# Two-layer network with three attention branches and a product-key expert layer

A Trainium2 kernel in raw Bass, and a series of changes to it. Each change is traced through the code, then its result is given.

The kernel runs two layers over 256 tokens held as two 128-row tiles. Each layer streams weight chunks into three `raw` buffers, splits them into high and low float32r parts on ACT and DVE, and multiplies them on PE into three rotating PSUM banks. The MLA, stick-breaking and forgetting attention branches then run as six units of branch and query tile, followed by gates, output projections and an expert layer whose one-hot masks come from Pool and DVE. The engines are ordered only by semaphores that count upward across layers. `had(name)` gives the count that a semaphore holds when a layer begins, and a wait on a `PER_LAYER` semaphore adds the layer's own progress to it.

## The inputs

The reference program's inputs, by name, type and shape:

~~~text
x: float32 [1, 256, 1024]
positions: int32 [1, 256]
norm1_g: float32 [2, 1024]
w_in: float32 [2, 1024, 5413]
mla_q_norm_g: float32 [2, 256]
w_uq: float32 [2, 256, 576]
mla_kv_norm_g: float32 [2, 128]
w_ukv: float32 [2, 128, 768]
fox_b_f: float32 [2, 5]
w_o_mla: float32 [2, 384, 1024]
w_o_sb: float32 [2, 320, 1024]
w_o_fox: float32 [2, 320, 1024]
b_gate: float32 [2, 3072]
w_out: float32 [2, 1024, 1024]
norm2_g: float32 [2, 1024]
peer_w_q: float32 [2, 1024, 2048]
peer_sub_keys: float32 [2, 2, 128, 128]
peer_u: float32 [2, 16384, 1024]
peer_v: float32 [2, 16384, 1024]
final_norm_g: float32 [1024]
~~~

## The kernel

This version passes the check below. Parts that the changes do not touch are left out, as marked.

~~~python
from contextlib import ExitStack
import numpy as np
import concourse.bass as bass
from concourse import mybir
F32 = mybir.dt.float32
F32R = mybir.dt.float32r
I32 = mybir.dt.int32
U32 = mybir.dt.uint32
ALU = mybir.AluOpType
ACT = mybir.ActivationFunctionType
AX = mybir.AxisListType
P = 128
D = 1024
KD = D // P
SEQ = 256
NT = SEQ // P
DEPTH = 2
CHUNK = 64
HD = 64
EPS = 1e-6
NEG = -1e30
LOWEST = -3.0e38
MH, MNOPE, MROPE, MV = 6, 64, 32, 64
MQK = MNOPE + MROPE
QL, KVL = 256, 128
SH, FH = 5, 5
PH, NK, HALF, TOPK = 8, 128, 128, 16
NEXP = NK * NK
W3 = SH * HD
GATES0 = QL + KVL + MROPE + 6 * W3 + FH
NG = 3 * D // P
SCALE_A = float(MQK) ** -0.5
SCALE_H = float(HD) ** -0.5
INV_SQRT2PI = float(1.0 / (2.0 * np.pi))
PI_IN = 3.1415925
TWO_PI = (6.28125, 0.0019350051879882812, 3.019915981956753e-07)
C_ID, C_IOTA, C_START, C_DSTART, C_I16, C_FREQ, C_END = 0, 128, 256, 272, 288, 304, 320
M_MLA, M_FOX, M_STRICT, M_TRIU, M_END = 0, 256, 512, 768, 1024
B_OF = [TOPK // (a + 1) for a in range(TOPK)]
STARTS = [sum(B_OF[:a]) for a in range(TOPK)]
NCAND = sum(B_OF)
SEGMENTS = [(0, 1, 16), (1, 1, 8), (2, 1, 5), (3, 1, 4), (4, 1, 3), (5, 3, 2), (8, 8, 1)]
JOBS = (
# ... lines 44 to 55 left out
NJ = len(JOBS)
J_GATE = [j for j, x in enumerate(JOBS) if x[0] == "gate"]
J_WO = J_GATE[-1] + 1
J_WOUT = J_WO + 6
J_WQ = J_WOUT + 4
SLOT = max(x[3] * x[4] for x in JOBS)
NRAW = 3
def groups_of(j):
    name, _, _, w, _, _, tokens = JOBS[j]
    if tokens:
        n = w // 2 if w > 512 or name == "uq" else w
        return [(tt, c, n) for tt in range(NT) for c in range(0, w, n)]
    return [(None, c, min(P, w - c)) for c in range(0, w, P)]
GROUPS = [groups_of(j) for j in range(NJ)]
FIRST = [sum(len(g) for g in GROUPS[:j]) for j in range(NJ + 1)]
NBANK = 3
HEADS = (MH, SH, FH)
UNITS = [(br, qt) for br in range(3) for qt in range(NT)]
def pt_batches(u):
    br, qt = UNITS[u]
    blocks = [(h, kt) for h in range(HEADS[br]) for kt in range(qt + 1)]
    return [blocks[n:n + 4] for n in range(0, len(blocks), 4)]
PT0 = [sum(len(pt_batches(v)) for v in range(u)) for u in range(len(UNITS) + 1)]
def g1(l, k): return l * KD + k
def g2(l, k): return (DEPTH + l) * KD + k
def gb(l, n): return 2 * DEPTH * KD + l * NG + n
def gq(l, k): return 2 * DEPTH * KD + DEPTH * NG + 2 * l + k
def gkv(l): return 2 * DEPTH * KD + DEPTH * NG + 2 * DEPTH + l
NVEC = gkv(DEPTH)
NU = len(UNITS)
PER_LAYER = {
    "masks": 16, "keys": 16,
    "whi": NJ, "wlo": NJ,
    "pj": FIRST[NJ],
    "ss": 2 * NT, "ms": 2, "rt": 2, "xn": 2,
    "xT": KD, "hhi": 2 * KD, "hlo": 2 * KD,
    "cms": 2, "crt": 1, "cn": 1, "cT": 1, "chi": 3, "clo": 3,
    "rope": 1, "mT": 6, "mTc": 6,
    "score": NU, "sfree": NU, "kz": 2,
    "ab": 2, "sb_w": 2, "ex": 2,
    "pmax": 4, "pexp": 4,
    "probs": NU, "pt": PT0[NU], "ptc": PT0[NU], "pv": NU,
    "ohi": NU, "olo": NU,
    "fz": 1, "fe": 2, "lf": 1, "cum": 1, "cumc": 1,
    "sig": 3, "yacc": KD, "yhi": KD, "ylo": KD,
    "keyT": 1, "keyTc": 1, "sc": 8, "scc": NT,
    "ge": NT, "gexp": NT, "slot": NT, "slotT": NT, "slotTc": NT,
    "oh1": SEQ // 4, "oh2": SEQ // 4, "k2": SEQ // 4, "g": SEQ // 4, "gc": SEQ // 4,
    "ut": NK, "uhi": NK, "ulo": NK, "s": NK, "gelu": NK,
    "w": NK, "wsp": NK, "wl": NK, "vhi": NK, "vlo": NK, "v": NK, "xnew": 4,
}
def build(nc, t_in, out):
    ctx = ExitStack()
    base = -(-nc.sbuf_base // 64) * 64
    def at(name, shape, off, dt=F32):
        return nc.alloc_sbuf_tensor_at(name, shape, dt, offset=base + off)
    def sem(name):
        return ctx.enter_context(nc.semaphore(name))
    with ctx:
# ... lines 115 to 119 left out
        trig = at("trig", [P, NT, 2, 16], 26208)
        st = at("st", [P, 104], 26464)
        ident = cst[:, C_ID:C_ID + P]
        iota = cst[:, C_IOTA:C_IOTA + P]
        ssq, msq, rms, rstd = (st[:, 8 * n:8 * n + 4] for n in range(4))
        mx, nmx, esum, rsum, ntot = (st[:, 32 + 6 * n:38 + 6 * n] for n in range(5))
        lf = st[:, 62:72].rearrange("p (t h) -> p t h", t=NT)
        nlf = st[:, 72:82].rearrange("p (t h) -> p t h", t=NT)
        cumq = st[:, 82:92].rearrange("p (t h) -> p t h", t=NT)
        bf = st[:, 92:92 + DEPTH * FH].rearrange("p (l h) -> p l h", l=DEPTH)
        S0 = 26880
        u_raw = [at(f"u_raw{i}", [P, D], S0 + 4096 * i) for i in range(2)]
        v_raw = [at(f"v_raw{i}", [P, D], S0 + 8192 + 4096 * i) for i in range(2)]
        u_hi = [at(f"u_hi{i}", [P, D], S0 + 16384 + 4096 * i, F32R) for i in range(2)]
        u_lo = [at(f"u_lo{i}", [P, D], S0 + 24576 + 4096 * i, F32R) for i in range(2)]
        v_hi = [at(f"v_hi{i}", [P, D], S0 + 32768 + 4096 * i, F32R) for i in range(2)]
        v_lo = [at(f"v_lo{i}", [P, D], S0 + 40960 + 4096 * i, F32R) for i in range(2)]
        wgt = at("wgt", [P, SEQ], S0 + 49152)
        w_hi = [at(f"w_hi{i}", [P, SEQ], S0 + 50176 + 1024 * i, F32R) for i in range(2)]
        w_lo = [at(f"w_lo{i}", [P, SEQ], S0 + 52224 + 1024 * i, F32R) for i in range(2)]
        G = at("G", [P, SEQ, NK], S0 + 54272)
# ... lines 141 to 158 left out
        A = at("A", [P, MH, SEQ], M0)
        B = at("B", [P, MH, SEQ], M0 + 6144)
        k_full = at("k_full", [P, NT, MH, MQK], M0 + 6144)
        rope_t = at("rope_t", [P, 4, MH, 16], M0)
        PT = at("PT", [P, 12, P], M0 + 12288)
# ... lines 164 to 172 left out
        C = at("C", [P, MH, SEQ], Q0 + 24576)
# ... lines 174 to 203 left out
        ps = ctx.enter_context(nc.psum_tensor("ps", [P, 8, 512], F32))
# ... lines 205 to 231 left out
            def __init__(self, l):
                self.l = l
            def __getitem__(self, name):
                return sems[name]
            def had(self, name, i=0):
                if name == "land":
                    return self.l * total[i]
                if name == "free":
                    return self.l * ((FIRST[NJ] - i + NBANK - 1) // NBANK)
                return self.l * (16 * NK // 2 if name in ("landu", "landv") else PER_LAYER[name])
        L = [Layer(l) for l in range(DEPTH)]
        def chunk(buf, j):
            return buf[:, 0:JOBS[j][3] * JOBS[j][4]].rearrange("p (k n) -> p k n", k=JOBS[j][4])
        def parts(j):
            k, r = JOBS[j][4], JOBS[j][5]
            return [(P, 0, k)] if r == P else [(P, 0, k - 1), (r, k - 1, k)]
        block = ctx.enter_context(nc.Block())
        @block.sync
        def _(sp):
            sp.dma_start(x[:, :, :], t_in["x"][0].rearrange("(t p) d -> p t d", p=P)).then_inc(s_boot, 16)
            sp.dma_start(cst[:, :], t_in["consts"][:, 0:C_END]).then_inc(s_boot, 16)
            for t, r0, n in (("norm1_g", g1(0, 0), DEPTH * KD), ("norm2_g", g2(0, 0), DEPTH * KD),
                             ("b_gate", gb(0, 0), DEPTH * NG), ("mla_q_norm_g", gq(0, 0), DEPTH * 2),
                             ("mla_kv_norm_g", gkv(0), DEPTH)):
                sp.dma_start(vecs[r0:r0 + n, :], t_in[t].rearrange("l (k p) -> (l k) p", p=P)).then_inc(s_boot, 16)
            sp.dma_start(pos_i[:, :], t_in["positions"][0].rearrange("(t p) -> p t", p=P),
                         allow_slow_non_contiguous=True).then_inc(s_boot, 16)
            sp.dma_start(st[:, 92:92 + DEPTH * FH], t_in["fox_b_f"].rearrange("l h -> (l h)").partition_broadcast(P)).then_inc(s_boot, 16)
            for l in range(DEPTH):
                s = L[l]
                if l:
                    sp.wait_ge(L[l - 1]["xnew"], L[l - 1].had("xnew") + 4)
                sp.dma_start(masks[:, :], t_in["consts"][:, C_END:C_END + M_END]).then_inc(s["masks"], 16)
                for j, (name, src, c0, w, kt, last, _) in enumerate(JOBS):
                    if j >= NRAW:
                        sp.wait_ge(s["wlo"], s.had("wlo") + j - NRAW + 1)
                    if name == "wq" and JOBS[j - 1][0] == "wout":
                        sp.wait_ge(s["ylo"], s.had("ylo") + KD)
                        sp.dma_start(keys[:, :, :], t_in["peer_sub_keys"][l].rearrange("s n c -> n s c")).then_inc(s["keys"], 16)
                    for rows, k0, k1 in parts(j):
                        sp.dma_start(chunk(raw[j % NRAW], j)[0:rows, k0:k1, :],
                                     t_in[src][l, k0 * P:(k1 - 1) * P + rows, c0:c0 + w].rearrange(
                                         "(k p) n -> p k n", p=rows)).then_inc(s["land"][j % NRAW], 16)
                sp.wait_ge(s["ylo"], s.had("ylo") + KD)
                def load_block(b, i):
                    sp.dma_start(u_raw[i][:, :], t_in["peer_u"][l, bass.ds(b * P, P), :]).then_inc(s["landu"][i], 16)
                def load_v(b, i):
                    sp.dma_start(v_raw[i][:, :], t_in["peer_v"][l, bass.ds(b * P, P), :]).then_inc(s["landv"][i], 16)
                for i in range(2):
                    load_block(i, i)
                    load_v(i, i)
                with sp.Fori(1, NK // 2) as n:
                    for i in range(2):
                        sp.wait_ge(s["ut"], s.had("ut") + 2 * n + (i - 1))
                        load_block(2 * n + i, i)
                        sp.wait_ge(s["vlo"], s.had("vlo") + 2 * n + (i - 1))
                        load_v(2 * n + i, i)
            sp.wait_ge(L[-1]["v"], L[-1].had("v") + NK)
            sp.dma_start(gain_f[:, :], t_in["final_norm_g"].partition_broadcast(P)).then_inc(s_gain, 16)
            for tt in range(NT):
                sp.wait_ge(s_y, tt + 1)
                sp.dma_start(out[0, tt * P:(tt + 1) * P, :], y_out[:, tt, :]).then_inc(s_out, 16)
            sp.wait_ge(s_out, 16 * NT)
        @block.gpsimd
        def _(pool):
            for l in range(DEPTH):
                s = L[l]
                if l:
                    pool.wait_ge(L[l - 1]["xnew"], L[l - 1].had("xnew") + 4)
                pool.memset(kT[HD:P, :, 0:4:2, :], 0.0).then_inc(s["kz"], 1)
                pool.memset(kT[0:HD, :, 1:4:2, :], 0.0).then_inc(s["kz"], 1)
                for tt in range(NT):
                    pool.wait_ge(s["slotTc"], s.had("slotTc") + tt + 1)
                    first = tt * 32
                    def take_keys(g, i):
                        pool.tensor_copy(key2[i][:, :], slotT[:, 1, bass.ds(4 * g, 4)]).then_inc(s["k2"], 1)
                    def one_hot(g, i, reuse=True, more=True):
                        if reuse:
                            pool.wait_ge(s["g"], s.had("g") + g - 1)
                        pool.wait_ge(s["k2"], s.had("k2") + g + 1)
                        if more:
                            if not isinstance(g, int) or g > 0:
                                pool.wait_ge(s["oh2"], s.had("oh2") + g)
                            take_keys(g + 1, 1 - i)
                        for t in range(4):
                            ins = pool.tensor_scalar(oh2[i][:, t, :], iota, key2[i][:, t:t + 1], None, ALU.is_equal)
                        ins.then_inc(s["oh2"], 1)
                    if first:
                        pool.wait_ge(s["oh2"], s.had("oh2") + first)
                    take_keys(first, 0)
                    for i in range(2):
                        one_hot(first + i, i, reuse=tt > 0)
                    with pool.Fori(1, 15) as n:
                        for i in range(2):
                            one_hot(2 * n + (first + i), i)
                    one_hot(first + 30, 0)
                    one_hot(first + 31, 1, more=False)
        @block.scalar
        def _(act):
            count = [0]
            def link(ins):
                count[0] += 1
                ins.then_inc(s_act, 1)
                act.wait_ge(s_act, count[0])
            act.wait_ge(s_bootT, 1)
            act.activation(vecT[:, 0:NVEC], ps[:, 0, 0:NVEC], ACT.Copy).then_inc(s_vecT, 1)
            act.wait_ge(s_ang, 1)
            act.activation(trig[:, :, 1, :], ang[:, :, :], ACT.Sin).then_inc(s_sin, 1)
            act.activation(half_s[:, :, :], ang[:, :, :], ACT.Sin, scale=0.5).then_inc(s_sin, 1)
            for l in range(DEPTH):
                s = L[l]
                def split_hi(j):
                    act.wait_ge(s["land"][j % NRAW], s.had("land", j % NRAW) + landed[j])
                    if j >= 2:
                        act.wait_ge(s["pj"], s.had("pj") + FIRST[j - 1])
                    ps_ = parts(j)
                    for rows, k0, k1 in ps_:
                        ins = act.activation(chunk(wb_hi[j % 2], j)[0:rows, k0:k1, :],
                                             chunk(raw[j % NRAW], j)[0:rows, k0:k1, :], ACT.Copy)
                    ins.then_inc(s["whi"], 1)
                def evac(j, n):
                    name = JOBS[j][0]
                    g = FIRST[j] + n
                    _, c0, rows = GROUPS[j][n]
                    act.wait_ge(s["pj"], s.had("pj") + g + 1)
                    src = ps[0:rows, g % NBANK, 0:SEQ]
                    if name == "wq":
                        ins = act.activation(pq[:, 2 * (j - J_WQ) + n, :], src, ACT.Copy)
                    elif name in ("qs", "qf"):
                        ins = act.activation(qT[0:rows, int(name == "qf"), n, :], src, ACT.Copy,
                                             scale=SCALE_H if name == "qs" else 1.0)
                    else:
                        for r in range(0, rows, HD):
                            ins = act.activation(kT[r:r + HD, int(name == "kf"), 2 * n + r // HD, :],
                                                 ps[r:r + HD, g % NBANK, 0:SEQ], ACT.Copy)
                    ins.then_inc(s["free"][g % NBANK], 1)
                def evacuated(j):
                    for g in range(FIRST[j + 1] - NBANK, FIRST[j + 1]):
                        act.wait_ge(s["free"][g % NBANK], s.had("free", g % NBANK) + g // NBANK + 1)
                def norm_act(which, gain):
                    if which == 0 and l:
                        act.wait_ge(L[l - 1]["xnew"], L[l - 1].had("xnew") + 4)
                    if which == 0 and l == 0:
                        act.wait_ge(s_boot, 16 * 9)
                    if which == 1:
                        evacuated(J_WQ - 1)
                    for tt in range(NT):
                        act.activation(xn[:, tt, :], x[:, tt, :], ACT.Square,
                                       accum_out=ssq[:, tt:tt + 1]).then_inc(s["ss"], 1)
                    act.wait_ge(s["ms"], s.had("ms") + which + 1)
                    act.activation(rms[:, 0:NT], msq[:, 0:NT], ACT.Sqrt).then_inc(s["rt"], 1)
                    for k in range(KD):
                        if k % 2 == 0:
                            act.wait_ge(s["xT"], s.had("xT") + (which * KD + k) // 2 + 1)
                        act.activation(h_hi[:, k, :], ps_norm[:, k, :], ACT.Copy,
                                       scale=vecT[:, gain(l, k):gain(l, k) + 1]).then_inc(s["hhi"], 1)
                def softmax_act(u):
                    br, qt = UNITS[u]
                    H, N = HEADS[br], P * (qt + 1)
                    if br == 1:
                        act.wait_ge(s["score"], s.had("score") + u + 1)
                        act.wait_ge(s["pt"], s.had("pt") + PT0[u])
                        z = ps_score[:, 0:H, 0:N]
                        link(act.activation(A[:, 0:H, 0:N], z, ACT.Abs))
                        link(act.activation(A[:, 0:H, 0:N], A[:, 0:H, 0:N], ACT.Exp, scale=-1.0))
                        act.activation(A[:, 0:H, 0:N], A[:, 0:H, 0:N], ACT.Ln, bias=1.0).then_inc(s["ab"], 1)
                        act.wait_ge(s["sb_w"], s.had("sb_w") + qt + 1)
                        for h in range(H):
                            ins = act.activation(A[:, h, 0:N], B[:, h, 0:N], ACT.Exp, bias=ntot[:, h:h + 1])
                        ins.then_inc(s["ex"], 1)
                        return
                    act.wait_ge(s["pmax"], s.had("pmax") + (u + 1 if br == 0 else u - 1))
                    for h in range(H):
                        ins = act.activation(A[:, h, 0:N], A[:, h, 0:N], ACT.Exp, bias=nmx[:, h:h + 1],
                                             scale=SCALE_A if br == 0 else SCALE_H,
                                             accum_out=esum[:, h:h + 1])
                    ins.then_inc(s["pexp"], 1)
                def pv_act(u):
                    br, qt = UNITS[u]
                    H = HEADS[br]
                    if u:
                        act.wait_ge(s["pv"], s.had("pv") + u)
                    at_ = 0
                    for n, batch in enumerate(pt_batches(u)):
                        act.wait_ge(s["pt"], s.had("pt") + PT0[u] + n + 1)
                        m = len(batch)
                        act.activation(PT[:, at_:at_ + m, :], ps_pt[:, 0:m * P].rearrange("p (m k) -> p m k", k=P),
                                       ACT.Copy).then_inc(s["ptc"], 1)
                        at_ += m
                    act.wait_ge(s["pv"], s.had("pv") + u + 1)
                    cols = slice(qt * P, (qt + 1) * P)
                    if H % 2 == 0:
                        ins = act.activation(o_hi[:, br, :, cols], ps_o[:, 0:3, :], ACT.Copy)
                    else:
                        act.activation(o_hi[:, br, 0:2, cols], ps_o[:, 0:2, :], ACT.Copy)
                        ins = act.activation(o_hi[0:64, br, 2, cols], ps_o[0:64, 2, :], ACT.Copy)
                    ins.then_inc(s["ohi"], 1)
                norm_act(0, g1)
                for j in range(3):
                    split_hi(j)
                evacuated(1)
                for tt in range(NT):
                    act.activation(C[:, tt, :], cq[:, tt, :], ACT.Square, accum_out=ssq[:, 2 * tt:2 * tt + 1])
                    ins = act.activation(C[:, 2 + tt, 0:KVL], ckv[:, tt, 0:KVL], ACT.Square,
                                         accum_out=ssq[:, 2 * tt + 1:2 * tt + 2])
                ins.then_inc(s["cms"], 1)
                act.wait_ge(s["cms"], s.had("cms") + 2)
                act.activation(rms[:, 0:4], msq[:, 0:4], ACT.Sqrt).then_inc(s["crt"], 1)
                split_hi(3)
                for n in range(3):
                    evac(2, n)
                act.wait_ge(s["cT"], s.had("cT") + 1)
                for k in range(3):
                    c = gq(l, k) if k < 2 else gkv(l)
                    act.activation(c_hi[:, k, :], ps_norm[:, k, :], ACT.Copy, scale=vecT[:, c:c + 1]).then_inc(s["chi"], 1)
                split_hi(4)
                for n in range(3):
# ... lines 449 to 452 left out
                for n in range(6):
                    act.wait_ge(s["mT"], s.had("mT") + n + 1)
                    act.activation(mqk[0:MQK, n // 3, 2 * (n % 3):2 * (n % 3) + 2, :],
                                   ps_score[0:MQK, 2 * (n % 3):2 * (n % 3) + 2, :], ACT.Copy).then_inc(s["mTc"], 1)
                split_hi(8)
                for n in range(3):
# ... lines 459 to 463 left out
                act.wait_ge(s["fz"], s.had("fz") + 1)
                act.activation(lf[:, :, :], nlf[:, :, :], ACT.Exp, scale=1.0).then_inc(s["fe"], 1)
                act.wait_ge(s["fe"], s.had("fe") + 1)
                act.activation(lf[:, :, :], lf[:, :, :], ACT.Ln, bias=1.0).then_inc(s["fe"], 1)
                for u in range(len(UNITS)):
                    split_hi(10 + 2 * u + 1)
                    softmax_act(u)
                    split_hi(10 + 2 * u + 2)
                    pv_act(u)
                evacuated(J_WO - 1)
                for br in range(3):
                    act.activation(gates[:, 8 * br:8 * br + 8, :], gates[:, 8 * br:8 * br + 8, :],
                                   ACT.Sigmoid).then_inc(s["sig"], 1)
                for j in range(J_WO + 1, J_WO + 6):
                    split_hi(j)
                    if j == J_WO + 3:
                        for n in range(4):
                            act.wait_ge(s["yacc"], s.had("yacc") + n + 1)
                            act.activation(y_hi[:, n, :], yacc[:, n, :], ACT.Copy).then_inc(s["yhi"], 1)
                split_hi(J_WOUT)
                for n in range(4):
                    act.wait_ge(s["yacc"], s.had("yacc") + 4 + n + 1)
                    act.activation(y_hi[:, 4 + n, :], yacc[:, n, :], ACT.Copy).then_inc(s["yhi"], 1)
                for j in range(J_WOUT + 1, J_WQ + 1):
                    split_hi(j)
                norm_act(1, g2)
                act.wait_ge(s["keyT"], s.had("keyT") + 1)
                act.activation(keysT[:, :, :], ps_o[:, 0:2, :], ACT.Copy).then_inc(s["keyTc"], 1)
                for j in range(J_WQ, NJ):
                    if j + 1 < NJ:
# ... lines 494 to 501 left out
                for tt in range(NT):
                    act.wait_ge(s["ge"], s.had("ge") + tt + 1)
                    act.activation(selv[:, :, :], selv[:, :, :], ACT.Exp).then_inc(s["gexp"], 1)
                    act.wait_ge(s["slotT"], s.had("slotT") + tt + 1)
                    act.activation(slotT[:, :, tt * P:tt * P + P],
                                   ps[:, 2, 0:3 * P].rearrange("p (n t) -> p n t", n=3), ACT.Copy).then_inc(s["slotTc"], 1)
                with act.Fori(0, 32) as n:
                    for i in range(2):
                        act.wait_ge(s["g"], s.had("g") + 2 * n + (i + 1))
                        act.activation(G[:, bass.ds(8 * n + 4 * i, 4), :],
                                       ps[:, i, :].rearrange("p (t k) -> p t k", t=4), ACT.Copy).then_inc(s["gc"], 1)
                def u_split(c, i):
                    act.wait_ge(s["ut"], s.had("ut") + c + 1)
                    act.activation(u_hi[i][:, :], ps_ut, ACT.Copy).then_inc(s["uhi"], 1)
                def cycle(c, i, first=False, last=False, n=None):
                    if not last:
                        if not (first and i == 0):
# ... lines 519 to 521 left out
                    if not first:
                        act.wait_ge(s["v"], s.had("v") + c - 1)
                    act.activation(v_hi[i][:, :], v_raw[i][:, :], ACT.Copy).then_inc(s["vhi"], 1)
                    act.wait_ge(s["s"], s.had("s") + c + 1)
                    if not (first and i == 0):
                        act.wait_ge(s["wl"], s.had("wl") + c)
                    act.activation(wgt[:, :], ps[:, 2 + i, 0:SEQ], ACT.Gelu).then_inc(s["gelu"], 1)
                    act.wait_ge(s["w"], s.had("w") + c + 1)
                    act.activation(w_hi[i][:, :], wgt[:, :], ACT.Copy).then_inc(s["wsp"], 1)
                u_split(0, 0)
                cycle(0, 0, first=True, n=0)
# ... lines 533 to 544 left out
        def _(pe):
            pe.wait_ge(s_boot, 16 * 9)
            pe.transpose(ps[:, 0, 0:NVEC], vecs[0:NVEC, :], ident[0:NVEC, 0:NVEC]).then_inc(s_bootT, 1)
            pe.wait_ge(s_vecT, 1)
            def three(out_, a_hi, a_lo, b_hi, b_lo, start, stop):
                pe.matmul(out_, a_hi, b_hi, start=start, stop=False)
                pe.matmul(out_, a_hi, b_lo, start=False, stop=False)
                return pe.matmul(out_, a_lo, b_hi, start=False, stop=stop)
            for l in range(DEPTH):
                s = L[l]
                def project(j, a_hi, a_lo, ready=None):
# ... lines 556 to 558 left out
                    for n, (tt, c0, m) in enumerate(GROUPS[j]):
                        g = FIRST[j] + n
                        b = g % NBANK
                        if g >= NBANK:
                            pe.wait_ge(s["free"][b], s.had("free", b) + g // NBANK)
                        if ready is not None and n == 0 and not isinstance(ready, str):
                            pe.wait_ge(*ready)
# ... lines 566 to 580 left out
                def norm_pe(which):
                    pe.wait_ge(s["xn"], s.had("xn") + which + 1)
                    for k in range(KD):
                        for tt in range(NT):
                            mm = pe.transpose(ps_norm[:, k, tt * P:tt * P + P], xn[:, tt, k * P:k * P + P], ident)
                        if k % 2:
                            mm.then_inc(s["xT"], 1)
                def scores(u):
                    br, qt = UNITS[u]
                    N = P * (qt + 1)
# ... lines 591 to 611 left out
                def pv(u):
                    br, qt = UNITS[u]
                    H = HEADS[br]
# ... lines 615 to 660 left out
                pe.matmul(ps[:, 7, 8:8 + FH], masks[:, M_TRIU:M_TRIU + P], lf[:, 1, :], start=False,
                          stop=True).then_inc(s["cum"], 1)
                pe.wait_ge(s["cumc"], s.had("cumc") + 1)
                for u in range(len(UNITS)):
# ... lines 665 to 681 left out
                for b in range(NBANK):
                    pe.wait_ge(s["free"][b], s.had("free", b) + (FIRST[NJ] - b + NBANK - 1) // NBANK)
                for tt in range(NT):
                    for b in range(4):
# ... lines 686 to 690 left out
                for tt in range(NT):
# ... lines 692 to 696 left out
                    for n in range(3):
                        mm = pe.transpose(ps[:, 2, n * P:n * P + P], slots[:, n, :], ident)
                    mm.then_inc(s["slotT"], 1)
                def weights(g, i, reuse):
                    pe.wait_ge(s["oh1"], s.had("oh1") + g + 1)
                    pe.wait_ge(s["oh2"], s.had("oh2") + g + 1)
                    if reuse:
                        pe.wait_ge(s["gc"], s.had("gc") + g - 1)
                    for t in range(4):
                        mm = pe.matmul(ps[:, i, t * P:t * P + P], oh2[i][:, t, :], oh1[i][:, t, :],
                                       start=True, stop=True)
                    mm.then_inc(s["g"], 1)
# ... lines 709 to 713 left out
                def transpose_block(c, i, n):
                    pe.wait_ge(s["landu"][i], s.had("landu", i) + 16 * n + 16)
                    for k in range(KD):
                        mm = pe.transpose(ps_ut[:, k * P:k * P + P], u_raw[i][:, k * P:k * P + P], ident)
                    mm.then_inc(s["ut"], 1)
                def activations(c, i, first=False):
                    pe.wait_ge(s["ulo"], s.had("ulo") + c + 1)
                    if not first:
                        pe.wait_ge(s["gelu"], s.had("gelu") + c - 1)
                    for k in range(KD):
                        e = slice(k * P, k * P + P)
                        mm = three(ps[:, 2 + i, 0:SEQ], u_hi[i][:, e], u_lo[i][:, e], h_hi[:, k, :], h_lo[:, k, :],
                                   k == 0, k == KD - 1)
                    mm.then_inc(s["s"], 1)
                def combine(c, i, start=False, stop=False):
                    pe.wait_ge(s["wl"], s.had("wl") + c + 1)
                    for tt in range(NT):
                        t = slice(tt * P, tt * P + P)
                        for hf in range(2):
                            o, d = ps[:, 4 + 2 * tt + hf, :], slice(512 * hf, 512 * hf + 512)
                            pe.matmul(o, w_hi[i][:, t], v_hi[i][:, d], start=start, stop=False)
                            pe.matmul(o, w_hi[i][:, t], v_lo[i][:, d], start=False, stop=False)
                        for hf in range(2):
                            o, d = ps[:, 4 + 2 * tt + hf, :], slice(512 * hf, 512 * hf + 512)
                            mm = pe.matmul(o, w_lo[i][:, t], v_hi[i][:, d], start=False, stop=stop)
                    mm.then_inc(s["v"], 1)
                pe.wait_ge(s["gc"], s.had("gc") + 64)
                transpose_block(0, 0, 0)
                pe.wait_ge(s["ulo"], s.had("ulo") + 1)
# ... lines 743 to 764 left out
        def _(dve):
            count = [0]
            def link(ins):
                count[0] += 1
                ins.then_inc(s_dve, 1)
                dve.wait_ge(s_dve, count[0])
            dve.wait_ge(s_boot, 16 * 9)
            link(dve.tensor_copy(pos[:, :], pos_i[:, :]))
            for tt in range(NT):
# ... lines 774 to 777 left out
            for part in TWO_PI:
                link(dve.scalar_tensor_tensor(out=ang[:, :, :], in0=turns[:, :, :], scalar=-part, in1=ang[:, :, :],
                                              op0=ALU.mult, op1=ALU.add))
            dve.tensor_scalar(ang[:, :, :], ang[:, :, :], PI_IN, -PI_IN, ALU.min, ALU.max).then_inc(s_ang, 1)
            dve.wait_ge(s_sin, 2)
            link(dve.tensor_tensor(half_s[:, :, :], half_s[:, :, :], half_s[:, :, :], ALU.mult))
            link(dve.tensor_scalar(trig[:, :, 0, :], half_s[:, :, :], -2.0, 1.0, ALU.mult, ALU.add))
            for l in range(DEPTH):
                s = L[l]
                def split_lo(j):
                    dve.wait_ge(s["whi"], s.had("whi") + j + 1)
                    for rows, k0, k1 in parts(j):
                        ins = dve.tensor_tensor(chunk(wb_lo[j % 2], j)[0:rows, k0:k1, :],
                                                chunk(raw[j % NRAW], j)[0:rows, k0:k1, :],
                                                chunk(wb_hi[j % 2], j)[0:rows, k0:k1, :].bitcast(F32), ALU.subtract)
                    ins.then_inc(s["wlo"], 1)
# ... lines 794 to 808 left out
                def group(j, n):
                    g = FIRST[j] + n
                    dve.wait_ge(s["pj"], s.had("pj") + g + 1)
                    return g % NBANK
                def evac_tokens(j, dst):
                    for n, (tt, c0, m) in enumerate(GROUPS[j]):
                        b = group(j, n)
                        w = min(m, dst.shape[-1])
                        ins = dve.tensor_copy(dst[:, tt, c0:c0 + w], ps[:, b, 0:w])
                        ins.then_inc(s["free"][b], 1)
                    return ins
                def written(j):
                    for g in range(max(FIRST[j], FIRST[j + 1] - NBANK), FIRST[j + 1]):
                        dve.wait_ge(s["free"][g % NBANK], s.had("free", g % NBANK) + g // NBANK + 1)
                def evac_gates(j):
                    for n in range(2):
                        b = group(j, n)
                        k = 2 * (j - J_GATE[0]) + n
                        c = gb(l, k)
                        dve.tensor_scalar(gates[:, k, :], ps[:, b, 0:SEQ], vecT[:, c:c + 1], None,
                                          ALU.add).then_inc(s["free"][b], 1)
                def rotate(src, dst, tt, heads):
                    w = MROPE // 2
                    cos = trig[:, tt, 0, :].unsqueeze(1).to_broadcast([P, heads, w])
                    sin = trig[:, tt, 1, :].unsqueeze(1).to_broadcast([P, heads, w])
                    r = [rope_t[:, n, 0:heads, :] for n in range(4)]
                    dve.tensor_tensor(r[0], src[:, :, 0:w], cos, ALU.mult)
                    dve.tensor_tensor(r[1], src[:, :, w:2 * w], sin, ALU.mult)
                    dve.tensor_tensor(r[2], src[:, :, 0:w], sin, ALU.mult)
                    link(dve.tensor_tensor(r[3], src[:, :, w:2 * w], cos, ALU.mult))
                    dve.tensor_tensor(dst[:, :, 0:w], r[0], r[1], ALU.subtract)
                    link(dve.tensor_tensor(dst[:, :, w:2 * w], r[2], r[3], ALU.add))
                def softmax_dve(u, part):
                    br, qt = UNITS[u]
                    H, N = HEADS[br], P * (qt + 1)
# ... lines 844 to 865 left out
                    if part == 0:
# ... lines 867 to 879 left out
                        dve.tensor_scalar(nmx[:, 0:H], mx[:, 0:H], -(SCALE_A if br == 0 else SCALE_H), None,
                                          ALU.mult).then_inc(s["pmax"], 1)
                    else:
                        dve.wait_ge(s["pexp"], s.had("pexp") + (u + 1 if br == 0 else u - 1))
                        link(dve.reciprocal(rsum[:, 0:H], esum[:, 0:H]))
                        dve.tensor_tensor(Au, Au, rsum[:, 0:H].unsqueeze(2).to_broadcast([P, H, N]),
                                          ALU.mult).then_inc(s["probs"], 1)
                def pv_dve(u):
                    br, qt = UNITS[u]
                    cols = slice(qt * P, (qt + 1) * P)
                    dve.wait_ge(s["ohi"], s.had("ohi") + u + 1)
                    pieces = [(P, 0, 3)] if HEADS[br] % 2 == 0 else [(P, 0, 2), (64, 2, 3)]
                    for r, a, b in pieces:
                        ins = dve.tensor_tensor(o_lo[0:r, br, a:b, cols], ps_o[0:r, a:b, :],
                                                o_hi[0:r, br, a:b, cols].bitcast(F32), ALU.subtract)
                    ins.then_inc(s["olo"], 1)
# ... lines 896 to 921 left out
                for n, (tt, c0, m) in enumerate(GROUPS[5]):
# ... lines 923 to 926 left out
                    ins = dve.tensor_copy(v_m[:, tt, h0 * MV:(h0 + 3) * MV].rearrange("p (h e) -> p h e", h=3),
                                          src[:, :, MNOPE:])
                    ins.then_inc(s["free"][b], 1)
                split_lo(6)
                split_lo(7)
# ... lines 932 to 951 left out
                link(dve.tensor_scalar(nlf[:, :, :], lf[:, :, :], -1.0 / SCALE_H, None, ALU.mult))
                dve.tensor_scalar(lf[:, :, :], lf[:, :, :], 1.0 / SCALE_H, None, ALU.mult).then_inc(s["lf"], 1)
                dve.wait_ge(s["cum"], s.had("cum") + 1)
                dve.tensor_copy(cumq[:, :, :], ps[:, 7, 0:16].rearrange("p (t h) -> p t h", t=NT)[:, :, 0:FH])\
# ... lines 956 to 965 left out
                for hf in range(2):
                    for br in range(3):
                        j = J_WO + 3 * hf + br
                        if j > J_WO:
                            split_lo(j)
                        dve.wait_ge(s["sig"], s.had("sig") + br + 1)
                        if hf == 1 and br == 0:
                            dve.wait_ge(s["yhi"], s.had("yhi") + 4)
                        for n in range(4):
                            b = group(j, n)
                            gt = gates[:, 8 * br + 4 * hf + n, :]
                            if br == 0:
                                dve.tensor_tensor(yacc[:, n, :], ps[:, b, 0:SEQ], gt, ALU.mult).then_inc(s["free"][b], 1)
                                continue
                            ins = dve.tensor_tensor(ytmp[:, n % 2, :], ps[:, b, 0:SEQ], gt, ALU.mult)
                            ins.then_inc(s["free"][b], 1)
                            g = FIRST[j] + n
                            dve.wait_ge(s["free"][b], s.had("free", b) + g // NBANK + 1)
                            ins = dve.tensor_tensor(yacc[:, n, :], yacc[:, n, :], ytmp[:, n % 2, :], ALU.add)
                            if br == 2:
                                ins.then_inc(s["yacc"], 1)
                    for n in range(4):
                        dve.wait_ge(s["yhi"], s.had("yhi") + 4 * hf + n + 1)
                        dve.tensor_tensor(y_lo[:, 4 * hf + n, :], yacc[:, n, :],
                                          y_hi[:, 4 * hf + n, :].bitcast(F32), ALU.subtract).then_inc(s["ylo"], 1)
                for j in range(J_WOUT, J_WOUT + 4):
                    split_lo(j)
                    c0 = 256 * (j - J_WOUT)
                    for n in range(NT):
                        b = group(j, n)
                        xs = x[:, n, c0:c0 + 256]
                        dve.tensor_tensor(xs, xs, ps[:, b, 0:256], ALU.add).then_inc(s["free"][b], 1)
                split_lo(J_WQ)
                norm_dve(1, g2)
# ... lines 1000 to 1045 left out
                    def bc(c0):
                        return cst[:, c0:c0 + 16].unsqueeze(1).to_broadcast([P, P, 16])
                    def keys16(t):
                        return t.unsqueeze(2).to_broadcast([P, PH, 16, 16])
# ... lines 1050 to 1070 left out
                def one_hot(g, i, t0, reuse):
                    if reuse:
                        dve.wait_ge(s["g"], s.had("g") + g - 1)
                    for t in range(4):
                        ins = dve.tensor_scalar(oh1[i][:, t, :], iota, slotT[:, 0, bass.ds(t0 + t, 1)],
                                                slotT[:, 2, bass.ds(t0 + t, 1)], ALU.is_equal, ALU.mult)
                    ins.then_inc(s["oh1"], 1)
# ... lines 1078 to 1083 left out
                def u_split(c, i):
                    dve.wait_ge(s["uhi"], s.had("uhi") + c + 1)
                    dve.tensor_tensor(u_lo[i][:, :], ps_ut, u_hi[i][:, :].bitcast(F32), ALU.subtract)\
                       .then_inc(s["ulo"], 1)
                def cycle(c, i, last=False):
                    if not last:
                        u_split(c + 1, 1 - i)
                    dve.wait_ge(s["vhi"], s.had("vhi") + c + 1)
                    dve.tensor_tensor(v_lo[i][:, :], v_raw[i][:, :], v_hi[i][:, :].bitcast(F32), ALU.subtract)\
                       .then_inc(s["vlo"], 1)
                    dve.wait_ge(s["gelu"], s.had("gelu") + c + 1)
                    w1 = wgt[:, :].unsqueeze(2)
                    dve.tensor_tensor(w1, w1, G[:, :, bass.ds(c, 1)], ALU.mult).then_inc(s["w"], 1)
                    dve.wait_ge(s["wsp"], s.had("wsp") + c + 1)
                    dve.tensor_tensor(w_lo[i][:, :], wgt[:, :], w_hi[i][:, :].bitcast(F32), ALU.subtract)\
                       .then_inc(s["wl"], 1)
# ... lines 1100 to 1137 left out
_INS = ["x", "positions", "norm1_g", "w_in", "mla_q_norm_g", "w_uq", "mla_kv_norm_g", "w_ukv", "fox_b_f",
        "w_o_mla", "w_o_sb", "w_o_fox", "b_gate", "w_out", "norm2_g", "peer_w_q", "peer_sub_keys",
        "peer_u", "peer_v", "final_norm_g"]
def kernel(**inputs):
# ... lines 1142 to 1145 left out
    for name in _INS + ["consts"]:
        a = constants() if name == "consts" else np.ascontiguousarray(inputs[name])
        arrays[f"in_{name}"] = a
        t_in[name] = nc.dram_tensor(f"in_{name}", a.shape, mybir.dt.from_np(a.dtype), kind="ExternalInput").ap()
    out = nc.dram_tensor("out_y", (1, SEQ, D), F32, kind="ExternalOutput").ap()
# ... lines 1151 to 1154 left out
~~~

## The check

Each version is built for the chip and then run in the instruction-level simulator with its race detector on. The run must end, and the outputs must be finite and agree with the reference within bounds. A version can fail by a data race (a PSUM bank conflict among them), a semaphore race, a deadlock, NaN or inf, wrong values, a read of memory that it has not written, or a refusal by the build. The simulator fills memory that was never written with NaN and refuses most reads of bytes that still belong to an earlier tile.

## Change 1, to the kernel above

~~~diff
--- before.py
+++ after.py
@@ -303,29 +303,19 @@
                 for tt in range(NT):
                     pool.wait_ge(s["slotTc"], s.had("slotTc") + tt + 1)
                     first = tt * 32
-                    def take_keys(g, i):
-                        pool.tensor_copy(key2[i][:, :], slotT[:, 1, bass.ds(4 * g, 4)]).then_inc(s["k2"], 1)
-                    def one_hot(g, i, reuse=True, more=True):
+                    def one_hot(g, i, t0, reuse):
                         if reuse:
                             pool.wait_ge(s["g"], s.had("g") + g - 1)
+                        pool.tensor_copy(key2[i][:, :], slotT[:, 1, bass.ds(t0, 4)]).then_inc(s["k2"], 1)
                         pool.wait_ge(s["k2"], s.had("k2") + g + 1)
-                        if more:
-                            if not isinstance(g, int) or g > 0:
-                                pool.wait_ge(s["oh2"], s.had("oh2") + g)
-                            take_keys(g + 1, 1 - i)
                         for t in range(4):
                             ins = pool.tensor_scalar(oh2[i][:, t, :], iota, key2[i][:, t:t + 1], None, ALU.is_equal)
                         ins.then_inc(s["oh2"], 1)
-                    if first:
-                        pool.wait_ge(s["oh2"], s.had("oh2") + first)
-                    take_keys(first, 0)
                     for i in range(2):
-                        one_hot(first + i, i, reuse=tt > 0)
-                    with pool.Fori(1, 15) as n:
+                        one_hot(first + i, i, (first + i) * 4, tt > 0)
+                    with pool.Fori(1, 16) as n:
                         for i in range(2):
-                            one_hot(2 * n + (first + i), i)
-                    one_hot(first + 30, 0)
-                    one_hot(first + 31, 1, more=False)
+                            one_hot(2 * n + (first + i), i, 8 * n + (first + i) * 4, True)
         @block.scalar
         def _(act):
             count = [0]
@@ -470,7 +460,8 @@
                     softmax_act(u)
                     split_hi(10 + 2 * u + 2)
                     pv_act(u)
-                evacuated(J_WO - 1)
+                for g in range(FIRST[J_WO] - NBANK, FIRST[J_WO]):
+                    act.wait_ge(s["free"][g % NBANK], s.had("free", g % NBANK) + g // NBANK + 1)
                 for br in range(3):
                     act.activation(gates[:, 8 * br:8 * br + 8, :], gates[:, 8 * br:8 * br + 8, :],
                                    ACT.Sigmoid).then_inc(s["sig"], 1)
@@ -818,7 +809,7 @@
                         ins.then_inc(s["free"][b], 1)
                     return ins
                 def written(j):
-                    for g in range(max(FIRST[j], FIRST[j + 1] - NBANK), FIRST[j + 1]):
+                    for g in range(FIRST[j], FIRST[j + 1]):
                         dve.wait_ge(s["free"][g % NBANK], s.had("free", g % NBANK) + g // NBANK + 1)
                 def evac_gates(j):
                     for n in range(2):
~~~

The change makes Pool's `one_hot` copy its own group's keys into `key2[i]` instead of prefetching the next group's, writes out the wait before the sigmoids, and makes `written` wait on every group. Two things are to be checked: whether each copy into `key2[i]` follows the last read of that buffer, and whether `k2`, `t0` and `g` name the same group on every iteration.

`one_hot` waits for `g` at `s.had("g") + g - 1`, copies into `key2[i]`, then reads it in four `tensor_scalar` calls, the last posting `oh2`. The previous reader of `key2[i]` is group g - 2. PE's `weights` waits for that group's `oh2` before its matmuls post `g`, so g - 1 posts place those reads before the copy. With `tt` = 0 the first two groups skip this wait. In layer 1 `slotTc` covers them, because ACT posts it after its layer 0 waits on `g` up to 64.

`first` is 0 or 32, and each tile runs 2 + 15 * 2 = 32 groups. `8 * n + (first + i) * 4` equals four times `2 * n + (first + i)`, so `t0` is 4g. Each group posts `k2` once, which makes its copy post g + 1 of 64, exactly the count waited for.

The sigmoid wait has the same range as `evacuated(J_WO - 1)`. The groups added to `written` use the same bank semaphores with thresholds below those of the last three, so they block nothing new.

Verdict: it passes the check.

Result: the version passed the check.

## Change 2, on top of change 1

~~~diff
--- before.py
+++ after.py
@@ -126,7 +126,7 @@
         lf = st[:, 62:72].rearrange("p (t h) -> p t h", t=NT)
         nlf = st[:, 72:82].rearrange("p (t h) -> p t h", t=NT)
         cumq = st[:, 82:92].rearrange("p (t h) -> p t h", t=NT)
-        bf = st[:, 92:92 + DEPTH * FH].rearrange("p (l h) -> p l h", l=DEPTH)
+        bf = st[:, 92:102].rearrange("p (l h) -> p l h", l=DEPTH)
         S0 = 26880
         u_raw = [at(f"u_raw{i}", [P, D], S0 + 4096 * i) for i in range(2)]
         v_raw = [at(f"v_raw{i}", [P, D], S0 + 8192 + 4096 * i) for i in range(2)]
@@ -256,7 +256,7 @@
                 sp.dma_start(vecs[r0:r0 + n, :], t_in[t].rearrange("l (k p) -> (l k) p", p=P)).then_inc(s_boot, 16)
             sp.dma_start(pos_i[:, :], t_in["positions"][0].rearrange("(t p) -> p t", p=P),
                          allow_slow_non_contiguous=True).then_inc(s_boot, 16)
-            sp.dma_start(st[:, 92:92 + DEPTH * FH], t_in["fox_b_f"].rearrange("l h -> (l h)").partition_broadcast(P)).then_inc(s_boot, 16)
+            sp.dma_start(st[:, 92:102], t_in["fox_b_f"].rearrange("l h -> (l h)").partition_broadcast(P)).then_inc(s_boot, 16)
             for l in range(DEPTH):
                 s = L[l]
                 if l:
@@ -460,8 +460,7 @@
                     softmax_act(u)
                     split_hi(10 + 2 * u + 2)
                     pv_act(u)
-                for g in range(FIRST[J_WO] - NBANK, FIRST[J_WO]):
-                    act.wait_ge(s["free"][g % NBANK], s.had("free", g % NBANK) + g // NBANK + 1)
+                evacuated(J_WO - 1)
                 for br in range(3):
                     act.activation(gates[:, 8 * br:8 * br + 8, :], gates[:, 8 * br:8 * br + 8, :],
                                    ACT.Sigmoid).then_inc(s["sig"], 1)
@@ -809,7 +808,7 @@
                         ins.then_inc(s["free"][b], 1)
                     return ins
                 def written(j):
-                    for g in range(FIRST[j], FIRST[j + 1]):
+                    for g in range(max(FIRST[j], FIRST[j + 1] - NBANK), FIRST[j + 1]):
                         dve.wait_ge(s["free"][g % NBANK], s.had("free", g % NBANK) + g // NBANK + 1)
                 def evac_gates(j):
                     for n in range(2):
~~~

The change writes the `bf` columns as `92:102`, calls `evacuated(J_WO - 1)` before the sigmoids, and limits `written` to the last `NBANK` groups of a job. Two things are to be checked: whether the waits `written` keeps on `free` imply that every group of the job is evacuated, and whether `evacuated(J_WO - 1)` covers the last writes of `gates`.

Group g lies on bank `g % NBANK`, and `written` waits there for `g // NBANK + 1` posts above the layer's start. PE begins a group with `g >= NBANK` only after `pe.wait_ge(s["free"][b], s.had("free", b) + g // NBANK)`, so posts on one bank come in group order. A job with three or more groups ends in three consecutive ones, which fall on three different banks, and their thresholds imply every earlier group. For a shorter job `max(FIRST[j], FIRST[j + 1] - NBANK)` is `FIRST[j]`, and all its groups are waited for.

`gates` is written by DVE in `evac_gates`, where the writing `tensor_scalar` itself posts `free`. `J_WO` is `J_GATE[-1] + 1`, so job `J_WO - 1` is the last gate job. `evacuated(J_WO - 1)` waits for the last three groups before `FIRST[J_WO]`, one per bank. By the same counting every earlier group is evacuated, including all `NG` = 24 gate planes, before ACT issues the sigmoids.

The `bf` columns end at 92 + 2 * 5 = 102, so the view and the DMA name the ten columns they named already.

Verdict: it passes the check.

Result: the version passed the check.

## Change 3, on top of change 2

~~~diff
--- before.py
+++ after.py
@@ -126,7 +126,7 @@
         lf = st[:, 62:72].rearrange("p (t h) -> p t h", t=NT)
         nlf = st[:, 72:82].rearrange("p (t h) -> p t h", t=NT)
         cumq = st[:, 82:92].rearrange("p (t h) -> p t h", t=NT)
-        bf = st[:, 92:102].rearrange("p (l h) -> p l h", l=DEPTH)
+        bf = st[:, 92:92 + DEPTH * FH].rearrange("p (l h) -> p l h", l=DEPTH)
         S0 = 26880
         u_raw = [at(f"u_raw{i}", [P, D], S0 + 4096 * i) for i in range(2)]
         v_raw = [at(f"v_raw{i}", [P, D], S0 + 8192 + 4096 * i) for i in range(2)]
@@ -256,7 +256,7 @@
                 sp.dma_start(vecs[r0:r0 + n, :], t_in[t].rearrange("l (k p) -> (l k) p", p=P)).then_inc(s_boot, 16)
             sp.dma_start(pos_i[:, :], t_in["positions"][0].rearrange("(t p) -> p t", p=P),
                          allow_slow_non_contiguous=True).then_inc(s_boot, 16)
-            sp.dma_start(st[:, 92:102], t_in["fox_b_f"].rearrange("l h -> (l h)").partition_broadcast(P)).then_inc(s_boot, 16)
+            sp.dma_start(st[:, 92:92 + DEPTH * FH], t_in["fox_b_f"].rearrange("l h -> (l h)").partition_broadcast(P)).then_inc(s_boot, 16)
             for l in range(DEPTH):
                 s = L[l]
                 if l:
@@ -348,11 +348,10 @@
                     if name == "wq":
                         ins = act.activation(pq[:, 2 * (j - J_WQ) + n, :], src, ACT.Copy)
                     elif name in ("qs", "qf"):
-                        ins = act.activation(qT[0:rows, int(name == "qf"), n, :], src, ACT.Copy,
-                                             scale=SCALE_H if name == "qs" else 1.0)
+                        ins = act.activation(qT[0:rows, name == "qf", n, :], src, ACT.Copy, scale=SCALE_H)
                     else:
                         for r in range(0, rows, HD):
-                            ins = act.activation(kT[r:r + HD, int(name == "kf"), 2 * n + r // HD, :],
+                            ins = act.activation(kT[r:r + HD, name == "kf", 2 * n + r // HD, :],
                                                  ps[r:r + HD, g % NBANK, 0:SEQ], ACT.Copy)
                     ins.then_inc(s["free"][g % NBANK], 1)
                 def evacuated(j):
~~~

The change evacuates both `qs` and `qf` into `qT` with `scale=SCALE_H`, indexes `qT` and `kT` with a bare comparison, and writes the `bf` columns through `DEPTH * FH`. Two things are to be checked: whether the `qf` scores carry `SCALE_H` exactly once by the end of `softmax_act`, and whether a Python bool index selects the same plane as the integer.

`evac` copies the `qf` projection into `qT` with `scale=SCALE_H`, where `SCALE_H` is 64 to the power -0.5, or 0.125. In `softmax_act` branch 1 returns early, after `Abs`, `Exp` with `scale=-1.0`, `Ln` and an `Exp` without `SCALE_H`, so the `qs` scores carry the factor once. Branch 2 goes on to the last `Exp`, whose `scale=SCALE_A if br == 0 else SCALE_H` applies 0.125 again. DVE builds `nmx` with the same factor, and it writes `lf` times -1 / `SCALE_H` into `nlf` and multiplies `lf` by 1 / `SCALE_H`, so the forget terms are prepared for exactly one scaling, the one in `Exp`.

A Python bool is an integer of value 0 or 1, so `name == "qf"` and `name == "kf"` pick plane 0 or 1 as before.

The query-key term of branch 2 is therefore multiplied by 1/64 where 1/8 is meant, while the forget terms keep their full weight. The row maximum and the sum `esum` come from the same scores, so each row still normalises to finite weights. All five heads of that branch, in both layers, attend with query-key logits eight times too small, and the output takes on wrong values.

Verdict: it gives wrong values.

Result: the version gave wrong values.

~~~text
output 0 (1, 256, 1024): relative error 1.937e-01 (under 2e-2 is asked for); farthest at (0, 27, 380): 0.5213121175765991 for 1.566415548324585
~~~
